# A change to a kernel

A Trainium2 kernel in raw Bass. Each change is traced through the code before it is run; then its result is given, and at the end why.

## The inputs

From the reference program:

~~~python
D_MODEL = 1024
BATCH = 1
SEQ = 256
DEPTH = 2
DEC_BATCH = 8
DEC_SEQ = 8
PAST_LEN = 2048
PAGE_SIZE = 128
N_EVEN = (DEPTH + 1) // 2
N_ODD = DEPTH // 2
RET_HEADS = 4
RET_DK = D_MODEL // 8
RET_DV = D_MODEL // 8
ML_HEADS = 4
ML_DK = D_MODEL // 8
ML_DV = D_MODEL // 8
ML_CONV = 4
HG_HEADS = 8
HG_DK = D_MODEL // 8
HG_DV = D_MODEL // 8
D_FF = 2816
N_EXPERTS = 8
TOP_K = 2
D_FF_EXPERT = 2816
RET_CHUNK = 128
ML_CHUNK = 128
HG_CHUNK = 16
ROPE_BASE = 10000.0
EPS = 1e-6
FORGET_BIAS_LO = 3.0
FORGET_BIAS_HI = 6.0
RET_W = RET_HEADS * RET_DV
ML_W = ML_HEADS * ML_DV
HG_W = HG_HEADS * HG_DV
AB_SPLITS = (RET_HEADS * RET_DK, RET_HEADS * RET_DK, RET_W, RET_W,
             ML_HEADS * ML_DK, ML_HEADS * ML_DK, ML_W, ML_W, ML_HEADS, ML_HEADS)
AB_IN = sum(AB_SPLITS)
C_SPLITS = (HG_HEADS * HG_DK, HG_HEADS * HG_DK, HG_W, HG_W)
C_IN = sum(C_SPLITS)
kernel_name = 'hybrid_retnet_mlstm_hgrn2_moe_step'
~~~

The reference program's inputs, by name, type and shape:

~~~text
x_prompt: float32 [1, 256, 1024]
x_sample: float32 [8, 8, 1024]
state_ret: float32 [1, 8, 4, 128, 128]
state_mlstm_c: float32 [1, 8, 4, 128, 128]
state_mlstm_n: float32 [1, 8, 4, 128]
state_mlstm_m: float32 [1, 8, 4]
state_conv: float32 [1, 8, 3, 1024]
state_hgrn: float32 [1, 8, 8, 128, 128]
ln_mix: float32 [2, 1024]
ln_ffn: float32 [2, 1024]
ln_final: float32 [1024]
w_in_ab: float32 [1, 1024, 4104]
b_gates_ab: float32 [1, 8]
conv_w_ab: float32 [1, 4, 1024]
conv_b_ab: float32 [1, 1024]
ret_gn: float32 [1, 512]
ml_gn: float32 [1, 512]
w_out_ab: float32 [1, 1024, 1024]
w_in_c: float32 [1, 1024, 4096]
hg_lower: float32 [2, 1024]
hg_gn: float32 [1, 1024]
w_out_c: float32 [1, 1024, 1024]
w_ffn_gate: float32 [1, 1024, 2816]
w_ffn_up: float32 [1, 1024, 2816]
w_ffn_down: float32 [1, 2816, 1024]
w_router: float32 [1, 1024, 8]
b_router: float32 [1, 8]
w_moe_gate: float32 [1, 8, 1024, 2816]
w_moe_up: float32 [1, 8, 1024, 2816]
w_moe_down: float32 [1, 8, 2816, 1024]
~~~

## The kernel

This version passes the check below. Parts that the changes do not touch are left out, as marked.

~~~python
import math
from contextlib import ExitStack
import numpy as np
import concourse.bass as bass
from concourse import mybir
F32 = mybir.dt.float32
I32 = mybir.dt.int32
F32R = mybir.dt.float32r
ALU = mybir.AluOpType
ACT = mybir.ActivationFunctionType
AX = mybir.AxisListType
P = 128
D = 1024
KD = D // P
TP = 256
NB, TS = 8, 8
SMP = NB * TS
NT = TP + SMP
BLK = [(0, 128), (128, 128), (256, 64)]
H4 = 4
HG = 8
DH = 128
# ... lines 23 to 31 left out
FC = 256
NFC = FF // FC
UNIT = 2048
DSTAGE = 2
DSPLIT = 2
NST = 3
CH = 512
NCH = 6
CHW = [CH] * 5 + [FC]
# ... lines 41 to 50 left out
GROUP = {"rq": 0, "rk": 1, "rv": 2, "rg": 3, "mq": 4, "mk": 5, "mv": 6, "mo": 7}
AB_STEPS = [(w.rstrip("0123456789"), int("0" + w.lstrip("abcdefghijklmnopqrstuvwxyz_"))) for w in """
# ... lines 53 to 65 left out
    mo2 state5 score6 finish5
    mo3 shift7 weigh6
    rg0 state6 score7 finish6 center0 center1
# ... lines 69 to 74 stand in the diff
for _name, _width in (("ident", P), ("ones", P), ("inv_d", P), ("eps", 1), ("pick", 16), ("center", P),
                      ("cos", NT), ("sin", NT), ("decay", H4 * 320), ("qdec", H4 * SMP), ("kdec", 3 * H4),
                      ("mmask", 192), ("reset", NT), ("minrow", NT), ("level", 7 * P),
# ... lines 78 to 89 left out
def constants():
# ... lines 91 to 103 left out
    half = DH // 2
# ... lines 105 to 133 left out
    put("reset", np.tile(np.where(start, 0.0, 1.0), (P, 1)))
    put("minrow", np.tile(np.where(start, -3e38, 3e38), (P, 1)))
    level = np.zeros((P, 7, P))
# ... lines 137 to 148 left out
def trunk_kernel(nc, A, O):
    with ExitStack() as ctx:
        def sb(name, shape, dt=F32):
            return ctx.enter_context(nc.sbuf_tensor(name, shape, dt))
        sems = {}
        def S(name):
            if name not in sems:
                sems[name] = ctx.enter_context(nc.semaphore(name))
            return sems[name]
        banks = [ctx.enter_context(nc.psum_tensor(f"bank{i}", [P, 512], F32)) for i in range(8)]
        base = -(-nc.sbuf_base // 32) * 32
        RING = (DSTAGE + 2 * DSPLIT) * UNIT
        ring = sb("ring", [P, RING])
        hT = sb("hT", [P, KD, NT])
        arena = sb("arena", [P, 26880])
        AT_RING, AT_HT, AT_ARENA = 0, RING, RING + KD * NT
        def parts(name, at, *shape):
            assert at % 8 == 0
            return nc.alloc_sbuf_tensor_at(name, [P, *shape], F32R, offset=base + 4 * at)
# ... lines 168 to 176 left out
        def C(name, rows=P):
            a, w = CONST[name]
            return cst[0:rows, a:a + w]
        def prow(name, k):
            return prm[:, PRM[name] + k:PRM[name] + k + 1]
        ident = C("ident")
# ... lines 183 to 185 left out
        def region(at, *shape):
            n = math.prod(shape)
            v = arena[:, at:at + n]
            if len(shape) == 1:
                return v
            if len(shape) == 2:
                return v.rearrange("p (a b) -> p a b", b=shape[1])
            return v.rearrange("p (a b c) -> p a b c", b=shape[1], c=shape[2])
# ... lines 194 to 199 stand in the diff
        VX = region(14592, NB // 2, DH)
        XC = region(15616, 4, XW)
        CV = region(17004, 2, CW)
# ... lines 203 to 205 left out
        EM = region(25072, 2, NT)
        ROW = region(25712, 3, NT)
        SQH = {"hn0": [region(15616 + NT * u if u < 6 else 20480 + NT * (u - 6), NT) for u in range(KD)],
# ... lines 209 to 217 stand in the diff
        NN = region(4224, P)
        CT = region(20256, KD, 27)
        CO = arena[0:27, 16480:16480 + D]
        CARRY = region(26672, KD, 24)
        FTH, FTL = parts("ff_hi", AT_ARENA, FT, NT), parts("ff_lo", AT_ARENA + FT * NT, FT, NT)
        NSG = 4
        SG = region(14080, NSG, NT)
# ... lines 225 to 232 stand in the diff
        AN, SL = region(6144, CH), region(6656, CH)
        AT_AT = {c: 2 * CH if c == NCH - 1 else CH * (c % 2) for c in range(NCH)}
        ATH, ATL = parts("at_hi", AT_ARENA + 7680, 2 * CH + FC), parts("at_lo", AT_ARENA + 8960, 2 * CH + FC)
# ... lines 236 to 262 left out
        step = -1
# ... lines 264 to 271 left out
        LB = small[:, 128:136]
        OMLB = small[:, 136:144]
        LBT = small[:, 144:168].rearrange("p (a b) -> p a b", b=8)
        QE = small[:, 168:296].rearrange("p (a b) -> p a b", b=SMP)
# ... lines 276 to 281 left out
        ES = C("decay")[:, 0:HG * SMP].rearrange("p (h n) -> p h n", n=SMP)
# ... lines 283 to 315 left out
        w_oc = A["w_out_c"][0].rearrange("(k p) n -> p k n", p=P)
        w_fg = A["w_ffn_gate"][0].rearrange("(k p) n -> p k n", p=P)
        w_fu = A["w_ffn_up"][0].rearrange("(k p) n -> p k n", p=P)
# ... lines 319 to 325 stand in the diff
        NDENSE = len(plan)
        place = {key: n for n, key in enumerate(plan)}
        dense_landed = [S(f"dense_landed_{s}") for s in range(DSTAGE)]
# ... lines 329 to 345 left out
        def after_fill(eng, name):
            kind, n = ticket[name]
            eng.wait_ge(filled[kind], n + 1)
        def after_empty(eng, name):
            kind, n = ticket[name]
            eng.wait_ge(emptied[kind], n + 1)
        def halves(X, j):
            m = 1 << j
            if j >= 3:
                w = X[:, :, 0:TP]
                if j == 7:
                    return w[:, :, 0:P], w[:, :, P:TP], w[:, :, P - 1:P]
                w = w.rearrange("p h (n m) -> p h n m", m=2 * m)
                return w[:, :, :, 0:m], w[:, :, :, m:2 * m], w[:, :, :, m - 1:m]
            w = X.rearrange("p h (n m) -> p (h n) m", m=2 * m)
            return w[:, :, 0:m], w[:, :, m:2 * m], w[:, :, m - 1:m]
        block = ctx.enter_context(nc.Block())
        @block.tensor
        def _(pe):
            mm = nc.tensor.matmul
            def open_bank(kind, ahead=0):
                n = count[kind] + ahead
                if n >= 4:
                    pe.wait_ge(emptied[kind], n - 3)
                return bank_of(kind, n)
            def close_bank(kind, ins, name):
                assert name not in ticket
                ticket[name] = (kind, count[kind])
                count[kind] += 1
                ins.then_inc(filled[kind], 1)
            def need_unit(*key):
                n = place[key]
                pe.wait_ge(S("dense_split"), n + 1)
                return unit_view(n, DWH), unit_view(n, DWL)
            def used_unit(key, kind, name):
                unit_read[place[key]] = (filled[kind], ticket[name][1] + 1)
# ... lines 382 to 385 left out
            def gemm_tile(w, cols, src, kind, name, ks, ready=None):
                b = open_bank(kind)
                for k in range(ks):
                    if ready is not None:
                        pe.wait_ge(S(ready), k + 1)
                    ins = product3(b[:, 0:NT], [x[:, k, cols:cols + P] for x in w], [x[:, k, :] for x in src],
                                   k == 0, k == ks - 1)
                close_bank(kind, ins, name)
            def token_tiles(w, src, key, tag):
                for i, (t0, tn) in enumerate(BLK):
                    b = open_bank("dve")
                    for k in range(KD):
                        ins = product3(b[0:tn, 0:256], [x[:, k, t0:t0 + tn] for x in src], [x[:, k, :] for x in w],
                                       k == 0, k == KD - 1)
                    close_bank("dve", ins, (tag, key[2], i))
                used_unit(key, "dve", (tag, key[2], 2))
# ... lines 402 to 405 left out
            def group_tiles(src, c, ready):
                for half in range(2):
                    key = ("ab", c, half)
# ... lines 409 to 424 left out
            def group_tokens(src, c, tag):
                for half in range(2):
                    key = ("ab", c, half)
# ... lines 428 to 455 left out
            def head_scales(tag):
                b = open_bank("act")
                for u in range(KD):
                    if tag == "hn0":
                        after_empty(pe, ("cen", u))
                    else:
                        pe.wait_ge(S("hn1_squares"), u + 1)
# ... lines 463 to 505 left out
            def weigh(b, left, probs, right, states):
# ... lines 507 to 511 left out
                for s in range(NB):
                    ins = mm(b[:, TP + s * TS:TP + (s + 1) * TS], states[:, s, :], right[:, s * TS:(s + 1) * TS],
                             start=False, stop=(s == NB - 1), skip_group_check=True)
                return ins
# ... lines 516 to 522 stand in the diff
                close_bank("dve", ins, ("num", layer, u))
                if layer == 0 and u >= H4:
                    b = open_bank("dve")
                    pe.wait_ge(S("qn"), u - H4 + 1)
                    ins = weigh(b, lambda i: ones[0:BLK[i][1], :], probs, WPS[:, u % 2, :], None)
                    close_bank("dve", ins, ("den", u))
            def state(layer, u):
# ... lines 530 to 540 left out
                pe.wait_ge(S(f"vx{layer}"), u + 1)
# ... lines 542 to 579 left out
            for name, u in AB_STEPS:
# ... lines 581 to 584 left out
                elif name in ("mq", "mk", "mo", "rg"):
                    key = ("ab", GROUP[name], u // 2)
# ... lines 587 to 589 left out
                elif name == "mv":
                    key = ("ab", GROUP[name], u)
                    token_tiles(need_unit(*key), HA, key, ("V", 0, 1))
# ... lines 593 to 630 left out
            for f in range(FT):
                key = ("ffn", f // 2, f % 2)
# ... lines 633 to 636 left out
            for m in range(KD):
                b = open_bank("dve")
                for half in range(2):
# ... lines 640 to 646 left out
                    if half == 0:
                        ins.then_inc(S("fd_half_used"), 1)
                        unit_read[place[("fd", m, 0)]] = (S("fd_half_used"), m + 1)
                close_bank("dve", ins, ("fd", m))
# ... lines 651 to 660 stand in the diff
                            at = slice(i * P, (i + 1) * P)
                            ins = mm(b[:, (2 * j + i) * P:(2 * j + i + 1) * P], K[:, h + j, at], Q[:, h + j, at],
# ... lines 663 to 722 stand in the diff
            pe.wait_ge(S("router_in"), 32)
            b = open_bank("act")
# ... lines 725 to 752 left out
            def spread():
                for g in range(2):
                    for m in range(4):
                        at = slice((4 * g + m) * P, (4 * g + m + 1) * P)
# ... lines 757 to 762 left out
            with pe.Fori(0, rounds) as it:
                def gate_up(c, q):
# ... lines 765 to 772 left out
                    ks = UNIT // n
                    for j in range(ks):
                        k = ks * q + j
                        for h in range(n // 512):
                            at = slice(h * 512, (h + 1) * 512)
# ... lines 778 to 780 left out
                def turn(c):
# ... lines 782 to 785 left out
                def down(c, r):
# ... lines 787 to 793 left out
                    for j in range(2):
                        ff = slice(AT_AT[c] + (2 * r + j) * P, AT_AT[c] + (2 * r + j + 1) * P)
                        for g in range(2):
                            at = slice(g * 512, (g + 1) * 512)
# ... lines 798 to 820 left out
        def _(sp):
# ... lines 822 to 825 left out
            def load_dense(n):
                if n >= DSTAGE:
                    sp.wait_ge(S("dense_split"), n - DSTAGE + 1)
                key, c, half = plan[n]
                v = unit_view(n, DST)
                sem = dense_landed[n % DSTAGE]
                if key == "ffn":
                    at = slice(c * FC + half * P, c * FC + half * P + P)
# ... lines 834 to 919 left out
        def _(act):
            tick = {"n": 0}
            act_step = S("act_step")
            def step(ins):
                tick["n"] += 1
                ins.then_inc(act_step, 1)
                return tick["n"]
            def take(name):
                after_fill(act, name)
                kind, n = ticket[name]
                assert kind == "act"
                return bank_of("act", n)
            def free(ins):
                ins.then_inc(emptied["act"], 1)
# ... lines 934 to 944 left out
            def split_dense():
                n = next(split, None)
                if n is None:
                    return
                act.wait_ge(dense_landed[n % DSTAGE], 32 * (n // DSTAGE + 1))
                if n >= DSPLIT:
                    act.wait_ge(*unit_read[n - DSPLIT])
                fn(unit_flat(n, DWH), unit_flat(n, DST), ACT.Copy).then_inc(S("dense_hi"), 1)
# ... lines 953 to 1032 left out
            def prompt_state(layer, u):
                b = take(("sp", layer, u))
                if u + 8 * layer >= 2:
                    act.wait_ge(S(f"sp_stored_{u % 2}"), 16 * ((u + 8 * layer) // 2))
                ins = fn(SPO[:, u % 2, :], b[:, 0:DH], ACT.Copy)
                if layer == 0 and u >= H4:
                    ins = fn(NRAW[:, u - H4, :], b[:, DH:DH + 9], ACT.Copy)
                free(ins)
                out = O["hg_p"] if layer else O["ret_p"] if u < H4 else O["mc_p"]
                after_empty(act, ("sp", layer, u))
                act.dma_start(out[0, 0, u if layer else u % H4], SPO[:, u % 2, :]).then_inc(S(f"sp_stored_{u % 2}"), 16)
# ... lines 1044 to 1122 left out
            for f in range(FT + 1):
# ... lines 1124 to 1128 left out
                if f > 0:
                    after_empty(act, ("fu", f - 1))
                    fn(FTH[:, f - 1, :], SG[:, (f - 1) % NSG, :], ACT.Copy).then_inc(S("ff_hi"), 1)
                if f < FT:
                    split_dense()
            for k in range(KD):
                split_dense()
                split_dense()
                squares("n2", lambda k: after_empty(act, ("fd", k)), (k,))
            act.wait_ge(S("lb_max"), 1)
# ... lines 1139 to 1176 stand in the diff
            root("n3")
            act.wait_ge(S("router_in"), 32)
            free(fn(LGT, take("logit_rows")[0:NE, 0:NT], ACT.Identity, bias=brt[:, 0:1]))
# ... lines 1180 to 1184 left out
            def split_high(done, p, k):
# ... lines 1186 to 1188 left out
                fn(WH[SLOT_OF[p]][:, :], STAGE[:, s, :], ACT.Copy).then_inc(S("unit_hi"), 1)
            def tokens_high(k):
                for g in range(2):
                    act.wait_ge(S("xg_full"), k + g + 1)
                    hi = XGH[:, 4 * g:4 * g + 4, :].rearrange("p k n -> p (k n)")
                    fn(hi, banks[g][:, :], ACT.Copy).then_inc(S("xg_high"), 1)
# ... lines 1195 to 1197 left out
            fn(GATE[:, :, :], GATE[:, :, :], ACT.Exp).then_inc(S("router_exp"), 1)
# ... lines 1199 to 1201 left out
            with act.Fori(0, rounds) as it:
                def silu(c):
# ... lines 1204 to 1207 left out
                    fn(SL[:, 0:n], banks[2 * (c % 2)][:, 0:n], ACT.Silu).then_inc(S("silu_done"), 1)
                def turned(c):
                    act.wait_ge(S("t_full"), it * NCH + c + 1)
                    n = CHW[c]
                    fn(ATH[:, AT_AT[c]:AT_AT[c] + n], banks[6 + c % 2][:, 0:n], ACT.Copy).then_inc(S("at_hi"), 1)
# ... lines 1213 to 1234 left out
            fn(SS[:, 0:1], C("eps"), ACT.Sqrt).then_inc(S("first_written"), 1)
            for i, (t0, tn) in enumerate(BLK):
# ... lines 1237 to 1239 left out
                fn(SS[0:tn, i:i + 1], SS[0:tn, i:i + 1], ACT.Sqrt, scale=1.0 / D, bias=C("eps", tn)).then_inc(
# ... lines 1241 to 1245 left out
        def _(dve):
# ... lines 1247 to 1249 left out
            def step(ins):
                tick["n"] += 1
                ins.then_inc(dve_step, 1)
                dve.wait_ge(dve_step, tick["n"])
            def take(name):
                after_fill(dve, name)
                kind, n = ticket[name]
                assert kind == "dve"
                return bank_of("dve", n)
            def free(ins):
                ins.then_inc(emptied["dve"], 1)
            split = iter(range(NDENSE))
            def split_dense():
                n = next(split, None)
                if n is None:
                    return
                dve.wait_ge(S("dense_hi"), n + 1)
                v.tensor_tensor(unit_flat(n, DWL), unit_flat(n, DST), unit_flat(n, DWH).bitcast(F32),
                                ALU.subtract).then_inc(S("dense_split"), 1)
# ... lines 1269 to 1309 left out
                    free(v.tensor_copy(V[0:tn, i, 512 * c:512 * (c + 1)], take((("V", 0, c), i))[0:tn, :]))
            def values(layer, c, half):
                at = 512 * c + 256 * half
                for i, (t0, tn) in enumerate(BLK):
                    free(v.tensor_copy(V[0:tn, i, at:at + 256], take((("V", layer, c), half, i))[0:tn, 0:256]))
# ... lines 1315 to 1320 left out
                step(v.tensor_tensor_scan(B_R, C("reset", H4), Z_R, 0.0, ALU.mult, ALU.add))
# ... lines 1322 to 1359 left out
            def new_states(layer, u, scale):
                slot = ST[:, u % NST]
                for g in range(2):
                    b = take(("ss", layer, u, g))
                    for s in range(4):
                        q = 4 * g + s
                        ins = v.scalar_tensor_tensor(out=slot[:, q, :], in0=slot[:, q, :], scalar=scale(q),
                                                     in1=b[:, s * DH:(s + 1) * DH], op0=ALU.mult, op1=ALU.add)
                    free(ins)
# ... lines 1369 to 1498 left out
            for f in range(FT + 1):
# ... lines 1500 to 1503 left out
                if f == FT // 2:
                    for i in range(NST):
                        dve.wait_ge(S(f"state_out_{i}"), 16 * len(range(i, KD, NST)))
                if f > 0:
                    dve.wait_ge(S("ff_hi"), f)
                    v.tensor_tensor(FTL[:, f - 1, :], SG[:, (f - 1) % NSG, :], FTH[:, f - 1, :].bitcast(F32),
                                    ALU.subtract).then_inc(S("ff_ready"), 1)
# ... lines 1511 to 1519 left out
            v.tensor_tensor(LBT[:, 1, :], bound[:, 1, :], LBT[:, 2, :], ALU.subtract).then_inc(S("lb_max"), 1)
# ... lines 1521 to 1523 left out
            step(v.tensor_tensor(LB, LBT[:, 1, :], LBT[:, 2, :], ALU.mult))
            step(v.tensor_scalar(OMLB, LB, -1.0, 1.0, ALU.mult, ALU.add))
# ... lines 1526 to 1625 stand in the diff
            projected_out("oc")
            normed("n3", "ln_ffn", 8, hT)
# ... lines 1628 to 1645 left out
            v.tensor_tensor(GATE[:, :, :], LG[:, :, :], V1[:, :].unsqueeze(2).to_broadcast([P, 3, NE]),
                            ALU.subtract).then_inc(S("router_diff"), 1)
# ... lines 1648 to 1664 left out
            v.tensor_scalar(IDX[:, :, :], ROW_OF[:, :, :], -1.0, None, ALU.add).then_inc(S("rows_known"), 1)
# ... lines 1666 to 1670 left out
            v.tensor_scalar(NIT[0:1, 0:1], RND[0:1, 3:4], float(NE), None, ALU.add).then_inc(S("rounds_known"), 1)
            def split_low(hi, p):
                s, w = STAGE_OF[p], SLOT_OF[p]
                dve.wait_ge(S("unit_hi"), hi)
                v.tensor_tensor(WL[w][:, :], STAGE[:, s, :], WH[w][:, :].bitcast(F32), ALU.subtract).then_inc(
                    S("unit_split"), 1)
            def tokens_low(k):
                for g in range(2):
                    dve.wait_ge(S("xg_high"), k + g + 1)
                    hi, lo = [X[:, 4 * g:4 * g + 4, :].rearrange("p k n -> p (k n)") for X in (XGH, XGL)]
                    v.tensor_tensor(lo, banks[g][:, :], hi.bitcast(F32), ALU.subtract).then_inc(S("xg_low"), 1)
# ... lines 1682 to 1695 left out
            with dve.Fori(0, rounds) as it:
# ... lines 1697 to 1703 left out
                def turned(c):
                    dve.wait_ge(S("at_hi"), it * NCH + c + 1)
                    at = slice(AT_AT[c], AT_AT[c] + CHW[c])
# ... lines 1707 to 1718 left out
            for i, (t0, tn) in enumerate(BLK):
                dve.wait_ge(S(f"second_in_{i}"), 16)
                dve.wait_ge(S("x_rows"), i + 1)
                for g in range(2):
                    at = slice(g * 512, (g + 1) * 512)
# ... lines 1724 to 1742 left out
        def _(pool):
# ... lines 1744 to 1754 left out
            def load_state(layer, u):
                pool.dma_start(ST[:, u % NST], src_of(layer, u).rearrange("b k v -> k b v")).then_inc(
                    S(f"state_in_{layer}_{u % NST}"), 16)
            def store_state(layer, u):
                after_empty(pool, ("ss", layer, u, 1))
                pool.dma_start(dst_of(layer, u).rearrange("b k v -> k b v"), ST[:, u % NST]).then_inc(
                    S(f"state_out_{u % NST}"), 16)
            def spread(layer, u):
                if u >= 1:
                    after_fill(pool, ("ss", layer, u - 1, 1))
                v1 = V[0:SMP, 2, u * DH:(u + 1) * DH].unsqueeze(1).to_broadcast([SMP, NB // 2, DH])
                m = C("hmask", SMP).unsqueeze(2).to_broadcast([SMP, NB // 2, DH])
                g.tensor_tensor(VX[0:SMP], v1, m, ALU.mult).then_inc(S(f"vx{layer}"), 1)
# ... lines 1768 to 1777 left out
            stored = [0] * NST
# ... lines 1779 to 1784 left out
            for name, u in AB_STEPS:
                if name in ("mq", "mk"):
                    conv_tail(4 * (GROUP[name] - 4) + u)
                elif name == "silu" and u >= 4:
                    pool.wait_ge(S("conv_silu"), u + 1)
                    g.tensor_scalar(K[:, u, :], K[:, u, :], DH ** -0.5, None, ALU.mult).then_inc(S("keys_scaled"), 1)
                elif name == "weigh":
# ... lines 1792 to 1796 left out
                    if 1 <= u <= KD - NST:
                        pool.wait_ge(S(f"state_out_{(u - 1) % NST}"), 16 * stored[(u - 1) % NST])
                        load_state(0, u - 1 + NST)
                    spread(0, u)
# ... lines 1801 to 1824 stand in the diff
                after_empty(pool, ("hn", i, 1))
                for j in range(2):
# ... lines 1827 to 1836 left out
            for s in range(NST):
                pool.wait_ge(S(f"state_out_{s}"), 16 * stored[s])
# ... lines 1839 to 1855 left out
    ins = {name[3:]: nc.dram_tensor(name, a.shape, F32, kind="ExternalInput").ap() for name, a in arrays.items()}
# ... lines 1857 to 1860 left out
~~~

## The check

Each version is built for the chip and then run in the instruction-level simulator with its race detector on. The run must end, and the outputs must be finite and agree with the reference within bounds. A version can fail by a data race, a semaphore race, a deadlock, NaN or inf, wrong values, a read of memory that it has not written, or a refusal by the build. The simulator fills memory that was never written with NaN and refuses most reads of bytes that still belong to an earlier tile.

## Change 1, to the kernel above

~~~diff
--- before.py
+++ after.py
@@ -69,6 +69,29 @@
     rg1 weigh7 center2 center3 gate0 gate1
     rg2 state7 finish7 center4 center5 gate2
     rg3 gate3 center6 n_out center7
+""".split()]
+C_GROUP = {"f": 2, "q": 0, "g": 6}
+C_STEPS = [(w.rstrip("0123456789"), int("0" + w.lstrip("abcdefghijklmnopqrstuvwxyz_"))) for w in """
+    f0 forget0 f1 forget1 f2 forget2 f3 forget3 ln0
+    q0 scan0 q1 q2 q3
+    f4 la0 f5 la1 f6 la2 f7 la3 sig1
+    q4 forget4 forget5 la4
+    q5 forget6 forget7 ln1 la5
+    q6 scan1 la6
+    q7 la7 silu1
+    v0 la8 end0 lb0 lb1
+    v1 kend0 turn0 lb2 lb3
+    v2 out0 turn1 state0 lb4
+    v3 out1 turn2 state1 lb5
+    g0 out2 lb6
+    g1 turn3 state2 lb7
+    g2 out3 lb8 end1
+    g3 state3 silug0 kend1
+    g4 turn4 gate0
+    g5 out4 turn5 state4 gate1
+    g6 out5 turn6 state5 gate2
+    g7 out6 turn7 state6 gate3 silug1
+    out7 gate4 gate5 gate6 state7 gate7
 """.split()]
 CONST = {}
 _at = 0
@@ -194,6 +217,7 @@
         Q = region(0, KD, NT)
         K = region(2560, KD, NT)
         G = region(5120, KD, NT)
+        GC = region(18176, KD, NT)
         V = region(7680, 3, D)
         ST = region(10752, NST, NB, DH)
         KN = region(13824, 2, 3, DH)
@@ -209,9 +233,9 @@
                "hn1": [region(15616 + NT * u, NT) for u in range(KD)]}
         ROT = region(13824, H4, NT)
         CUM = region(15616, KD, NT)
-        LV = [region(18176, KD, NT), region(20736, KD, NT)]
+        LV = [[region(18176 + (2 * s + i) * 4 * NT, 4, NT) for i in range(2)] for s in range(2)]
         PH = region(23296, HG, 448)
-        OH = region(20736, KD, NT)
+        OH = region(0, KD, NT)
         XN = region(0, 3, D)
         PN = region(3072, P)
         CN = region(3200, D)
@@ -225,8 +249,8 @@
         SQF = {"n1": region(15360, KD, NT), "n2": region(15360, KD, NT),
                "n3": region(7680, KD, NT)}
         HH = parts("h_hi", AT_HT, KD, NT)
-        NX2 = region(10752, KD, NT)
-        HL_A, HL_C, HL_O = parts("h_lo_a", AT_ARENA + 22064, KD, NT), parts("h_lo_c", AT_ARENA + 10752, KD, NT), \
+        NX2 = region(5120, KD, NT)
+        HL_A, HL_C, HL_O = parts("h_lo_a", AT_ARENA + 22064, KD, NT), parts("h_lo_c", AT_ARENA + 5120, KD, NT), \
             parts("h_lo_o", AT_ARENA + 20736, KD, NT)
         HN = region(4096, 3, D)
         XS, YS = region(4096, D), region(5120, D)
@@ -319,7 +343,7 @@
         w_fd = A["w_ffn_down"][0].rearrange("(k p) n -> p k n", p=P)
         AB_ORDER = [0, 1, 2, 4, 5, 6, 7, 3]
         WIDE = (0, 1, 2)
-        C_ORDER = [2, 3, 0, 1, 4, 5, 6, 7]
+        C_ORDER = [2, 0, 3, 1, 4, 5, 6, 7]
         plan = [(kind, c, half) for kind, order in (("ab", AB_ORDER), ("oab", range(2)), ("ffn", range(NFC)),
                                                     ("fd", range(KD)), ("c", C_ORDER), ("oc", range(2)))
                 for c in order for half in range(2)]
@@ -516,7 +540,7 @@
             def outputs(layer, u, probs, probs_ready, right):
                 values = lambda i: V[0:BLK[i][1], i, u * DH:(u + 1) * DH]
                 probs_ready()
-                pe.wait_ge(S(f"qe{layer}"), u + 1)
+                pe.wait_ge(S(f"qe{layer}"), u // 4 + 1 if layer else u + 1)
                 pe.wait_ge(S(f"state_in_{layer}_{u % NST}"), 16 * (u // NST + 1))
                 b = open_bank("dve")
                 ins = weigh(b, values, probs, right, ST[:, u % NST])
@@ -651,10 +675,13 @@
                 used_unit(("fd", m, 1), "dve", ("fd", m))
             rms("n2")
             HC = (HH, HL_C)
-            def same_scores():
-                pe.wait_ge(S("hgrn_k"), HG)
-                after_empty(pe, ("c", 1, 3))
-                for h in range(0, HG, 2):
+            def same_scores(s):
+                pe.wait_ge(S("hgrn_k"), 4 * s + 4)
+                if s == 0:
+                    after_empty(pe, ("c", "q", 3))
+                else:
+                    pe.wait_ge(S("q_silu"), 1)
+                for h in range(4 * s, 4 * s + 4, 2):
                     b = open_bank("dve")
                     for j in range(2):
                         for i in range(2):
@@ -663,60 +690,54 @@
                                      start=True, stop=True)
                     close_bank("dve", ins, ("diag", h))
                 b = open_bank("dve")
-                for h in range(HG):
-                    ins = mm(b[0:SMP, h * SMP:(h + 1) * SMP], K[:, h, TP:NT], Q[:, h, TP:NT], start=True, stop=True)
-                close_bank("dve", ins, ("diag", "s"))
-            def level_scores(j):
-                L = LV[j % 2]
-                pe.wait_ge(S("level_k"), 8 - j)
-                pe.wait_ge(S("level_q"), 8 - j)
+                for h in range(4):
+                    ins = mm(b[0:SMP, h * SMP:(h + 1) * SMP], K[:, 4 * s + h, TP:NT], Q[:, 4 * s + h, TP:NT],
+                             start=True, stop=True)
+                close_bank("dve", ins, ("diag", s, "s"))
+            def level_scores(s, j):
+                L = LV[s][j % 2]
+                pe.wait_ge(S(f"level_mul{s}"), 8 - j)
                 if j == 7:
-                    for g in range(2):
-                        b = open_bank("dve")
-                        for h in range(4):
-                            ins = mm(b[:, h * P:(h + 1) * P], L[:, 4 * g + h, 0:P], L[:, 4 * g + h, P:TP],
-                                     start=True, stop=True)
-                        close_bank("dve", ins, ("lv", j, g))
+                    b = open_bank("dve")
+                    for h in range(4):
+                        ins = mm(b[:, h * P:(h + 1) * P], L[:, h, 0:P], L[:, h, P:TP], start=True, stop=True)
+                    close_bank("dve", ins, ("lv", s, j))
                     return
-                for h in range(0, HG, 2):
+                for h in range(0, 4, 2):
                     b = open_bank("dve")
                     for q in range(2):
                         for i in range(2):
                             at = slice(i * P, (i + 1) * P)
                             ins = mm(b[:, (2 * q + i) * P:(2 * q + i + 1) * P], L[:, h + q, at], L[:, h + q, at],
                                      start=True, stop=True)
-                    close_bank("dve", ins, ("lv", j, h))
+                    close_bank("dve", ins, ("lv", s, j, h) if h == 0 or j < 3 else ("lv", s, j))
                 if j < 3:
                     b = open_bank("dve")
-                    for h in range(HG):
+                    for h in range(4):
                         ins = mm(b[0:SMP, h * SMP:(h + 1) * SMP], L[:, h, TP:NT], L[:, h, TP:NT], start=True, stop=True)
-                    close_bank("dve", ins, ("lv", j, "s"))
-            for c in C_ORDER:
-                for half in range(2):
-                    key = ("c", c, half)
-                    w = need_unit(*key)
-                    if c in (4, 5):
-                        token_tiles(w, HC, key, ("V", 1, c - 4))
+                    close_bank("dve", ins, ("lv", s, j))
+            for name, u in C_STEPS:
+                if name in C_GROUP:
+                    key = ("c", C_GROUP[name] + u // 4, u % 4 // 2)
+                    gemm_tile(need_unit(*key), u % 2 * P, HC, "act", ("c", name, u), KD,
+                              "n2_h" if (name, u) == C_STEPS[0] else None)
+                    if u % 2:
+                        used_unit(key, "act", ("c", name, u))
+                elif name == "v":
+                    key = ("c", 4 + u // 2, u % 2)
+                    token_tiles(need_unit(*key), HC, key, ("V", 1, u // 2))
+                elif name in ("la", "lb"):
+                    if u == 0:
+                        same_scores("ab".index(name[1]))
                     else:
-                        for j in range(2):
-                            first = c == C_ORDER[0] and half == 0 and j == 0
-                            gemm_tile(w, j * P, HC, "act", ("c", c, 2 * half + j), KD, "n2_h" if first else None)
-                        used_unit(key, "act", ("c", c, 2 * half + 1))
-                    if c >= 4:
-                        i = 2 * (c - 4) + half
-                        if i == 0:
-                            same_scores()
-                        else:
-                            level_scores(8 - i)
-            level_scores(0)
-            for u in range(HG + 1):
-                if u > 0:
-                    outputs(1, u - 1, PH[:, u - 1, :], lambda: None, Q[:, u - 1, TP:NT])
-                if u < HG:
-                    pe.wait_ge(S("hgrn_kend"), u + 1)
+                        level_scores("ab".index(name[1]), 8 - u)
+                elif name == "turn":
+                    pe.wait_ge(S("hgrn_kend"), u // 4 + 1)
                     turn_keys(1, u)
-                if u > 0:
-                    state(1, u - 1)
+                elif name == "out":
+                    outputs(1, u, PH[:, u, :], lambda: after_empty(pe, ("lv", u // 4, 0)), Q[:, u, TP:NT])
+                elif name == "state":
+                    state(1, u)
             head_scales("hn1")
             projection_out("oc", (HH, HL_O))
             rms("n3")
@@ -1139,38 +1160,54 @@
             fn(LBT[:, 0:2, :], LBT[:, 0:2, :], ACT.Exp).then_inc(S("lb_exp"), 1)
             root("n2")
             high("n2", NX2)
-            def level_exps(j):
-                act.wait_ge(S("level_diff"), 8 - j)
-                L = LV[j % 2]
+            def level_exps(s, j):
+                act.wait_ge(S(f"level_diff{s}"), 8 - j)
+                L = LV[s][j % 2]
                 cols = slice(0, TP) if j >= 3 else slice(0, NT)
-                fn(L[:, :, cols], L[:, :, cols], ACT.Exp).then_inc(S("level_exp"), 1)
-            for c in C_ORDER:
-                for half in range(2):
-                    for h in (2 * half, 2 * half + 1) if c not in (4, 5) else ():
-                        b = take(("c", c, h))
-                        if c in (2, 3):
-                            free(fn(K[:, 4 * (c - 2) + h, :], b[:, 0:NT], ACT.Sigmoid))
-                        elif c in (0, 1):
-                            free(fn(Q[:, 4 * c + h, :], b[:, 0:NT], ACT.Silu))
-                        else:
-                            free(fn(G[:, 4 * (c - 6) + h, :], b[:, 0:NT], ACT.Silu))
+                fn(L[:, :, cols], L[:, :, cols], ACT.Exp).then_inc(S(f"level_exp{s}"), 1)
+            for name, u in C_STEPS:
+                if name in C_GROUP:
+                    b = take(("c", name, u))
+                    if name == "f":
+                        free(fn(K[:, u, :], b[:, 0:NT], ACT.Sigmoid if u < 4 else ACT.Copy))
+                    elif name == "q":
+                        free(fn(Q[:, u, :], b[:, 0:NT], ACT.Silu if u < 4 else ACT.Copy))
+                    else:
+                        if u == 4:
+                            act.wait_ge(S("hgrn_kend"), 1)
+                        free(fn(GC[:, u, :], b[:, 0:NT], ACT.Copy))
+                    if u % 2:
+                        split_dense()
+                elif name == "v":
                     split_dense()
-                    if c >= 4:
-                        level_exps(7 - (2 * (c - 4) + half))
-                if c == 1:
-                    for h in range(HG):
-                        act.wait_ge(S("forget"), h + 1)
-                        fn(LV[1][:, h, :], LV[1][:, h, :], ACT.Ln).then_inc(S("forget_ln"), 1)
-            act.wait_ge(S("end_diff"), 1)
-            fn(LV[1][:, :, :], LV[1][:, :, :], ACT.Exp).then_inc(S("end_exp"), 1)
-            fn(ES[:, :, :], CUM[:, :, TP:NT], ACT.Exp).then_inc(S("end_exp"), 1)
-            for u in range(HG + 1):
-                if u < HG:
+                elif name == "sig":
+                    after_empty(act, ("c", "f", 7))
+                    fn(K[:, 4:8, :], K[:, 4:8, :], ACT.Sigmoid).then_inc(S("f_sigmoid"), 1)
+                elif name == "ln":
+                    act.wait_ge(S("forget"), 4 * u + 4)
+                    fn(LV[u][1][:, :, :], LV[u][1][:, :, :], ACT.Ln).then_inc(S("forget_ln"), 1)
+                elif name == "silu":
+                    after_empty(act, ("c", "q", 7))
+                    fn(Q[:, 4:8, :], Q[:, 4:8, :], ACT.Silu).then_inc(S("q_silu"), 1)
+                elif name == "silug":
+                    after_empty(act, ("c", "g", 4 * u + 3))
+                    at = slice(4 * u, 4 * u + 4)
+                    fn(GC[:, at, :], GC[:, at, :], ACT.Silu).then_inc(S("g_silu"), 1)
+                elif name in ("la", "lb"):
+                    if u < 8:
+                        level_exps("ab".index(name[1]), 7 - u)
+                elif name == "end":
+                    act.wait_ge(S("end_diff"), u + 1)
+                    at = slice(4 * u, 4 * u + 4)
+                    fn(LV[u][1][:, :, :], LV[u][1][:, :, :], ACT.Exp).then_inc(S("end_exp"), 1)
+                    fn(ES[:, at, :], CUM[:, at, TP:NT], ACT.Exp).then_inc(S("end_exp"), 1)
+                elif name == "turn":
                     keys(1, u, None)
-                if u > 0:
-                    prompt_state(1, u - 1)
-                    after_empty(act, ("num", 1, u - 1))
-                    fn(SQH["hn1"][u - 1], OH[:, u - 1, :], ACT.Square).then_inc(S("hn1_squares"), 1)
+                elif name == "out":
+                    after_empty(act, ("num", 1, u))
+                    fn(SQH["hn1"][u], OH[:, u, :], ACT.Square).then_inc(S("hn1_squares"), 1)
+                elif name == "state":
+                    prompt_state(1, u)
             head_roots("hn1")
             high("mix1", OH, "hn1")
             projected_out("oc", "n3")
@@ -1526,100 +1563,112 @@
             dve.wait_ge(S("stores"), 16 * 6)
             normed("n2", "ln_mix", 8, NX2, HL_C)
             def forget(h):
-                after_empty(dve, ("c", 2 + h // 4, h % 4))
-                v.tensor_scalar(LV[1][:, h, :], K[:, h, :], OMLB[:, h:h + 1], LB[:, h:h + 1], ALU.mult,
+                s, i = h // 4, h % 4
+                if s == 0:
+                    after_empty(dve, ("c", "f", h))
+                else:
+                    dve.wait_ge(S("f_sigmoid"), 1)
+                v.tensor_scalar(LV[s][1][:, i, :], K[:, h, :], OMLB[:, h:h + 1], LB[:, h:h + 1], ALU.mult,
                                 ALU.add).then_inc(S("forget"), 1)
                 dve.wait_ge(S("forget"), h + 1)
-                v.tensor_scalar(K[:, h, :], LV[1][:, h, :], -1.0, 1.0, ALU.mult, ALU.add).then_inc(S("hgrn_k"), 1)
-            def level_differences(j):
-                L = LV[j % 2]
-                ls, lt, _ = halves(L, j)
-                cs, ct, ref = halves(CUM, j)
+                v.tensor_scalar(K[:, h, :], LV[s][1][:, i, :], -1.0, 1.0, ALU.mult, ALU.add).then_inc(S("hgrn_k"), 1)
+            def of_half(X, s, j):
+                return halves(X[:, 4 * s:4 * s + 4, :], j)
+            def level_differences(s, j):
+                ls, lt, _ = halves(LV[s][j % 2], j)
+                cs, ct, ref = of_half(CUM, s, j)
                 v.tensor_tensor(lt, ct, ref.to_broadcast(list(ct.shape)), ALU.subtract)
-                v.tensor_tensor(ls, ref.to_broadcast(list(cs.shape)), cs, ALU.subtract).then_inc(S("level_diff"), 1)
-            def level_queries(j):
-                L = LV[j % 2]
-                _, lt, _ = halves(L, j)
-                _, qt, _ = halves(Q, j)
-                dve.wait_ge(S("level_exp"), 8 - j)
-                v.tensor_tensor(lt, lt, qt, ALU.mult).then_inc(S("level_q"), 1)
+                v.tensor_tensor(ls, ref.to_broadcast(list(cs.shape)), cs, ALU.subtract).then_inc(S(f"level_diff{s}"), 1)
+            def level_products(s, j):
+                ls, lt, _ = halves(LV[s][j % 2], j)
+                dve.wait_ge(S(f"level_exp{s}"), 8 - j)
+                v.tensor_tensor(lt, lt, of_half(Q, s, j)[1], ALU.mult)
+                v.tensor_tensor(ls, ls, of_half(K, s, j)[0], ALU.mult).then_inc(S(f"level_mul{s}"), 1)
             level = C("level").rearrange("p (j n) -> p j n", n=P)
-            def level_scores(j):
+            def level_scores(s, j):
                 if j == 7:
-                    for g in range(2):
-                        b = take(("lv", j, g))
-                        free(v.tensor_copy(PH[:, 4 * g:4 * g + 4, P:TP], b[:, :].rearrange("p (h n) -> p h n", n=P)))
+                    b = take(("lv", s, j))
+                    free(v.tensor_copy(PH[:, 4 * s:4 * s + 4, P:TP], b[:, :].rearrange("p (h n) -> p h n", n=P)))
                     return
-                for h in range(0, HG, 2):
-                    b = take(("lv", j, h))
+                mask = level[:, j, :].bitcast(mybir.dt.uint32).unsqueeze(1).to_broadcast([P, 2, P])
+                for h in range(0, 4, 2):
+                    b = take(("lv", s, j, h) if h == 0 or j < 3 else ("lv", s, j))
                     for q in range(2):
-                        for i in range(2):
-                            at = 0 if i == 0 else TP
-                            ins = v.copy_predicated(PH[:, h + q, at:at + P], level[:, j, :].bitcast(mybir.dt.uint32),
-                                                    b[:, (2 * q + i) * P:(2 * q + i + 1) * P])
+                        both = PH[:, 4 * s + h + q, 0:384].rearrange("p (i n) -> p i n", n=P)[:, 0:3:2, :]
+                        ins = v.copy_predicated(both, mask, b[:, 2 * q * P:2 * (q + 1) * P].rearrange("p (i n) -> p i n", n=P))
                     free(ins)
                 if j < 3:
-                    b = take(("lv", j, "s"))
-                    mask = level[0:SMP, j, 0:SMP].bitcast(mybir.dt.uint32)
-                    for h in range(HG):
-                        ins = v.copy_predicated(PH[0:SMP, h, 384:448], mask, b[0:SMP, h * SMP:(h + 1) * SMP])
+                    b = take(("lv", s, j))
+                    mask = level[0:SMP, j, 0:SMP].bitcast(mybir.dt.uint32).unsqueeze(1).to_broadcast([SMP, 4, SMP])
+                    free(v.copy_predicated(PH[0:SMP, 4 * s:4 * s + 4, 384:448], mask,
+                                           b[0:SMP, 0:4 * SMP].rearrange("p (h n) -> p h n", n=SMP)))
+            def same_scores(s):
+                for h in range(4 * s, 4 * s + 4, 2):
+                    b = take(("diag", h))
+                    for q in range(2):
+                        both = PH[:, h + q, 0:384].rearrange("p (i n) -> p i n", n=P)[:, 0:3:2, :]
+                        ins = v.tensor_tensor(both, b[:, 2 * q * P:2 * (q + 1) * P].rearrange("p (i n) -> p i n", n=P),
+                                              ident.unsqueeze(1).to_broadcast([P, 2, P]), ALU.mult)
                     free(ins)
-            def same_scores():
-                for h in range(0, HG, 2):
-                    b = take(("diag", h))
-                    bv = b[:, :].rearrange("p (h i n) -> p h i n", i=2, n=P)
-                    for q in range(2):
-                        v.tensor_tensor(PH[:, h + q, 0:P], bv[:, q, 0, :], ident, ALU.mult)
-                        ins = v.tensor_tensor(PH[:, h + q, TP:384], bv[:, q, 1, :], ident, ALU.mult)
-                    free(ins)
-                b = take(("diag", "s"))
-                free(v.tensor_tensor(PH[0:SMP, :, 384:448], b[0:SMP, :].rearrange("p (h n) -> p h n", n=SMP),
-                                     ident[0:SMP, 0:SMP].unsqueeze(1).to_broadcast([SMP, HG, SMP]), ALU.mult))
-            for c in C_ORDER:
-                for half in range(2):
-                    if c in (2, 3):
-                        for j in range(2):
-                            forget(4 * (c - 2) + 2 * half + j)
-                    if c in (4, 5):
-                        values(1, c - 4, half)
+                b = take(("diag", s, "s"))
+                free(v.tensor_tensor(PH[0:SMP, 4 * s:4 * s + 4, 384:448],
+                                     b[0:SMP, 0:4 * SMP].rearrange("p (h n) -> p h n", n=SMP),
+                                     ident[0:SMP, 0:SMP].unsqueeze(1).to_broadcast([SMP, 4, SMP]), ALU.mult))
+            for name, u in C_STEPS:
+                if name in C_GROUP:
+                    if u % 2:
+                        split_dense()
+                elif name == "v":
+                    values(1, u // 2, u % 2)
                     split_dense()
-                    if c >= 4:
-                        i = 2 * (c - 4) + half
-                        if i == 0:
-                            after_empty(dve, ("c", 1, 3))
-                        level_queries(7 - i)
-                        if i == 0:
-                            same_scores()
+                elif name == "forget":
+                    forget(u)
+                elif name == "scan":
+                    dve.wait_ge(S("forget_ln"), u + 1)
+                    for h in range(4):
+                        ins = v.tensor_tensor_scan(CUM[:, 4 * u + h, :], C("reset"), LV[u][1][:, h, :], 0.0, ALU.mult, ALU.add)
+                    step(ins)
+                    level_differences(u, 7)
+                elif name in ("la", "lb"):
+                    s = "ab".index(name[1])
+                    if u == 0:
+                        if s == 0:
+                            after_empty(dve, ("c", "q", 3))
                         else:
-                            level_scores(8 - i)
-                        if i < 7:
-                            level_differences(6 - i)
-                if c == 1:
-                    for h in range(HG):
-                        dve.wait_ge(S("forget_ln"), h + 1)
-                        ins = v.tensor_tensor_scan(CUM[:, h, :], C("reset"), LV[1][:, h, :], 0.0, ALU.mult, ALU.add)
-                    step(ins)
-                    level_differences(7)
-            end = LV[1]
-            v.tensor_tensor(end[:, :, 0:TP], CUM[:, :, TP - 1:TP].to_broadcast([P, HG, TP]), CUM[:, :, 0:TP], ALU.subtract)
-            for h in range(HG):
-                cs = CUM[:, h, TP:NT].rearrange("p (b t) -> p b t", t=TS)
-                ins = v.tensor_tensor(end[:, h, TP:NT].rearrange("p (b t) -> p b t", t=TS),
-                                      cs[:, :, TS - 1:TS].to_broadcast([P, NB, TS]), cs, ALU.subtract)
-            ins.then_inc(S("end_diff"), 1)
-            level_scores(0)
-            dve.wait_ge(S("end_exp"), 2)
-            for h in range(HG):
-                v.tensor_tensor(K[:, h, :], K[:, h, :], end[:, h, :], ALU.mult).then_inc(S("hgrn_kend"), 1)
-                v.tensor_tensor(Q[:, h, TP:NT], Q[:, h, TP:NT], ES[:, h, :], ALU.mult).then_inc(S("qe1"), 1)
-            for u in range(HG + 1):
-                if u > 0:
-                    w = u - 1
-                    free(v.tensor_copy(OH[:, w, :], take(("num", 1, w))[:, 0:NT]))
-                    dec = ES[:, w, :].rearrange("p (b t) -> p b t", t=TS)[:, :, TS - 1]
-                    new_states(1, w, lambda q: dec[:, q:q + 1])
-                    dve.wait_ge(S("hn1_squares"), w + 1)
-                    v.scalar_tensor_tensor(out=OH[:, w, :], in0=OH[:, w, :], scalar=prow("hg_gn", w), in1=G[:, w, :],
+                            dve.wait_ge(S("q_silu"), 1)
+                    if u < 8:
+                        level_products(s, 7 - u)
+                    if u < 7:
+                        if u > 0:
+                            after_fill(dve, ("lv", s, 8 - u))
+                        level_differences(s, 6 - u)
+                    if u == 0:
+                        same_scores(s)
+                    else:
+                        level_scores(s, 8 - u)
+                elif name == "end":
+                    at = slice(4 * u, 4 * u + 4)
+                    end = LV[u][1]
+                    v.tensor_tensor(end[:, :, 0:TP], CUM[:, at, TP - 1:TP].to_broadcast([P, 4, TP]), CUM[:, at, 0:TP],
+                                    ALU.subtract)
+                    cs = CUM[:, at, TP:NT].rearrange("p h (b t) -> p h b t", t=TS)
+                    v.tensor_tensor(end[:, :, TP:NT].rearrange("p h (b t) -> p h b t", t=TS),
+                                    cs[:, :, :, TS - 1:TS].to_broadcast([P, 4, NB, TS]), cs,
+                                    ALU.subtract).then_inc(S("end_diff"), 1)
+                elif name == "kend":
+                    at = slice(4 * u, 4 * u + 4)
+                    dve.wait_ge(S("end_exp"), 2 * u + 2)
+                    v.tensor_tensor(K[:, at, :], K[:, at, :], LV[u][1][:, :, :], ALU.mult).then_inc(S("hgrn_kend"), 1)
+                    v.tensor_tensor(Q[:, at, TP:NT], Q[:, at, TP:NT], ES[:, at, :], ALU.mult).then_inc(S("qe1"), 1)
+                elif name == "out":
+                    free(v.tensor_copy(OH[:, u, :], take(("num", 1, u))[:, 0:NT]))
+                elif name == "state":
+                    dec = ES[:, u, :].rearrange("p (b t) -> p b t", t=TS)[:, :, TS - 1]
+                    new_states(1, u, lambda q: dec[:, q:q + 1])
+                elif name == "gate":
+                    dve.wait_ge(S("hn1_squares"), u + 1)
+                    dve.wait_ge(S("g_silu"), u // 4 + 1)
+                    v.scalar_tensor_tensor(out=OH[:, u, :], in0=OH[:, u, :], scalar=prow("hg_gn", u), in1=GC[:, u, :],
                                            op0=ALU.mult, op1=ALU.mult).then_inc(S("gated1"), 1)
             dve.wait_ge(S("gated1"), HG)
             mix(OH, "hn1", lambda u: None, HL_O)
@@ -1801,24 +1850,21 @@
                 elif name == "state":
                     store_state(0, u)
                     stored[u % NST] += 1
-            for j in range(7, -1, -1):
-                pool.wait_ge(S("level_exp"), 8 - j)
-                ls, ks = halves(LV[j % 2], j)[0], halves(K, j)[0]
-                g.tensor_tensor(ls, ls, ks, ALU.mult).then_inc(S("level_k"), 1)
-            after_empty(pool, (("V", 1, 1), 1, 2))
-            after_fill(pool, ("c", 7, 3))
+            after_fill(pool, ("fd", KD - 1))
             for u in range(NST):
                 pool.wait_ge(S(f"state_out_{u}"), 16 * stored[u])
                 load_state(1, u)
-            for u in range(KD + 1):
-                if u < KD:
+            for name, u in C_STEPS:
+                if name == "turn":
+                    if u % 2 == 0:
+                        after_empty(pool, (("V", 1, u // 4), u % 4 // 2, 2))
                     spread(1, u)
-                if u > 0:
-                    store_state(1, u - 1)
-                    stored[(u - 1) % NST] += 1
-                    if u - 1 + NST < KD:
-                        pool.wait_ge(S(f"state_out_{(u - 1) % NST}"), 16 * stored[(u - 1) % NST])
-                        load_state(1, u - 1 + NST)
+                elif name == "out" and 1 <= u <= KD - NST:
+                    pool.wait_ge(S(f"state_out_{(u - 1) % NST}"), 16 * stored[(u - 1) % NST])
+                    load_state(1, u - 1 + NST)
+                elif name == "state":
+                    store_state(1, u)
+                    stored[u % NST] += 1
             pool.wait_ge(S("rows_written"), 16 * NZERO)
             pool.wait_ge(S("rows_known"), 1)
             for i, (t0, tn) in enumerate(BLK):
~~~

### Trace

**Step 1. Hunks in order.**
- `C_GROUP`, `C_STEPS`: one step list for all engines.
- `GC` at 18176; `LV` becomes `LV[s][i]`, four 1280-float buffers; `OH` moves to 0; `NX2` and `HL_C` move to 5120.
- `C_ORDER = [2, 0, 3, 1, 4, ...]`.
- PE: `qe1` counted per half; `same_scores(s)`, `level_scores(s, j)`; loop over `C_STEPS`.
- ACT: loop over `C_STEPS`, batched Sigmoid, Silu, Ln and Exp.
- DVE: halves, `level_products` (takes over the Pool multiply), 3-D mask copies, `end`, `kend`, `gate`.
- Pool: level multiplies removed, `load_state` earlier, loop over `C_STEPS`.

**Step 2. Arena map.** Q is 0..2560, K 2560..5120, HL_C and NX2 5120..7680, V 7680..10752, ST 10752..13824, KN to 14592, VX to 15104, CUM 15616..18176. LV[0][0] is 18176..19456, LV[0][1] to 20736, LV[1][0] to 22016, LV[1][1] to 23296, and PH runs to 26880. Intended overlaps are GC[0:4] on LV[0][0], GC[4:8] on LV[0][1], OH on Q, squares `hn1` on CUM, HL_O on LV[1]. No growth.

**Step 3. Does NX2 at 5120 destroy live FFN data?** FTH is 0..7040 and FTL 7040..14080, both read by the `fd` matmuls. DVE's `normed("n2")` needs the rms, fed by `squares("n2", ... after_empty(act, ("fd", k)))` for all eight k. The last `fd` tile has then been filled and drained. HL_C stays intact through g7: K ends at 5120 and V starts at 7680.

**Step 4. Early state loads.** Pool waits `after_fill(pool, ("fd", KD - 1))`, then `state_out_{u}` at 16*stored. ST overlaps only FTL; the Trainium skill states that matmuls complete in program order, so the last `fd` fill covers all reads. NX2 has left 10752, which was the other user.

**Step 5. Weight units.** `f0 f1` is ("c",2,0), `f2 f3` (2,1), `q0..q3` (0,0),(0,1), `f4..f7` (3,·), `q4..q7` (1,·), `v` 4 and 5, `g` 6 and 7. That is exactly the new `C_ORDER`. Splits on ACT: 4+4+4 odd-u steps plus 4 v steps, 16, equal to the old 8*2; DVE the same. Each unit's `used_unit` is set at odd u or by `token_tiles`, before the split of unit n+2 waits on it.

**Step 6. Half 0, first trips.** DVE forget0..3 raise `hgrn_k` to 4; ACT ln0 waits `forget` 4 and raises `forget_ln` to 1; scan0 waits 1, then `level_differences(0,7)` raises `level_diff0` to 1. At la0 ACT exps j=7 (`level_exp0`=1); DVE multiplies (`level_mul0`=1), writes j=6 into LV[0][0], then drains diag. PE la0 waits `hgrn_k` 4 and `("c","q",3)`, which q3 precedes. At la1 PE waits `level_mul0` 1 for j=7.

DVE now reads K, which it wrote itself in `forget`; is that ordered? `level_products` waits on `level_exp`, which follows `level_diff`, incremented by DVE after the K writes. That chain passes through ACT.

**Step 7. Middle and last trips, buffer reuse.** At la4 DVE multiplies j=3, waits `("lv",0,4)`, then writes j=2 into LV[0][0], the buffer PE just finished reading. The key exists for every j: j=7 closes it once, j from 6 to 3 at h=2, j<3 after the sample scores. At la7 DVE multiplies j=0 and drains j=1; at la8 PE waits `level_mul0` 8.

**Step 8. Can the fill wait exhaust the banks?** DVE waits for a whole level before freeing any of it. A level opens at most three banks (two plus samples for j<3). All earlier `dve` tickets were freed in earlier list steps, so four slots suffice. v takes three, freed by `values`; out and state take one and two, drained in the same list order. The frees also keep ticket order, so the counts of `emptied["dve"]` mean the same tickets.

**Step 9. Half 1.** sig1 waits `("c","f",7)`; forget4..7 wait `f_sigmoid`; ln1 waits `forget` 8; scan1 gives `level_diff1`=1 before lb0. PE's `same_scores(1)` waits `hgrn_k` 8 and `q_silu`, produced by silu1 in the q7 row. None of these steps waits on a later entry.

**Step 10. GC on LV[0].** ACT's g0 writes LV[0][0] after `take(("c","g",0))`. PE issued that tile after la8, and completion is in order, so LV[0][0] has no reader left. For g4, `act.wait_ge(S("hgrn_kend"), 1)` follows DVE's read of LV[0][1] in kend0. PE's last read there, j=1, was at la7.

**Step 11. end, kend, turn, out.** end0 overwrites LV[0][1] after DVE drained `("lv",0,1)`. ACT raises `end_exp` to 2, kend0 waits 2; half 1 waits 4. PE turn waits `hgrn_kend` 1 or 2. out0 waits `qe1` 1, issued after `values` for v0 and v1, covering heads 0 to 3; out4 waits 2, after v3. `probs_ready` waits `("lv", u // 4, 0)`, the last PH write of that half.

OH[u] overwrites Q[u]: DVE takes num u, so PE's last read of Q[u] is done; its own level products are earlier. ACT squares into CUM[u] after `after_empty(("num",1,u))`; DVE's last CUM reads (end0 before out0, end1 before out4) precede it, and ACT's own ES exp is earlier. gate waits both `hn1_squares` and `g_silu`. HL_O lands on LV[1] only after kend1 and the gates.

**Step 12. Pool.** turn1 spreads after `ss` of u=0, which PE's state0 makes using `vx1` 1 from turn0. Even turns wait the V half covering heads u and u+1. out1 reloads slot 0 with u=3 after state0; out5 loads u=7 after state4. PE out3 needs the out1 load, out7 the out5 load. One DMA per slot is in flight. The bodies of `keys`, `turn_keys` and part of `state` are left out; the turn u, state u-1 order within each half matches the old loop, and state3 now precedes turn4, which is safer for KN.

**Step 13. Operands.** `both` picks columns 0..128 and 256..384 of PH, shape [128,2,128]; the mask broadcasts to the same, and the data is 256 bank columns. Only one input is PSUM, as the skill requires of VectorE. Sample forms are [64,4,64] from 256 columns. The `end` pattern has three free dims (4,8,8), no more than the `halves` patterns already used by `tensor_tensor`. The partition dim is untouched. A zero-step mask is an operand form not settled by the printed lines.

**Step 14. Weighing.** No cycle, unordered pair or wrong index was found. The riskiest new access is GC over LV[0], closed by PE order before the g0 ticket and by `act.wait_ge(S("hgrn_kend"), 1)`. Remaining doubt lies in the unseen `keys` and SP lines and the strided predicated copy. The forecast is a pass.

Verdict before the run: it passes the check (chance of passing: 82 in 100).

### Result

The version failed with a data race.

~~~text
RaceCondition: Single-core race (core 0)
WRITE(arena) without proper synchronization with prior op READ(arena) which is DVE instruction #440, but this WRITE is only synchronized with DVE instructions through #439.
Prior Instruction I-8599 : DVE TensorScalarPtr wait:S[forget]>=4 out=[dt.float32@arena_set+3520:[[26880, 128], [1, 320]]] in=[dt.float32@arena_set+20416:[[26880, 128], [1, 320]], -1, 1] op0=AluOpType.mult reverse0=False op1=AluOpType.add reverse1=False apply_transpose=False is_tensor_scalar_addr=False is_scalar_tensor_tensor=False is_tensor_tensor_scan=False negate_second_output=False  update:S[hgrn_k]++1
Current Instruction I-7176 : ACT Activation wait:S[forget]>=4 out=[dt.float32@arena_set+19456:[[26880, 128], [1, 1280]]] in=[dt.float32@arena_set+19456:[[26880, 128], [1, 1280]], 0, 1, 0] func=ActivationFunctionType.Ln  update:S[forget_ln]++1
~~~

## Trying a fix

The current instruction is ACT's `Ln`, which writes 1280 floats from arena 19456, that is `LV[0][1]`, after waiting `forget` >= 4. The prior one is DVE #440, which reads 320 floats at 20416 = 19456 + 3 * 320, `LV[0][1][:, 3, :]`, writes K[3] at 3520 and increments `hgrn_k`. In `forget(h)` the first `tensor_scalar` raises `forget` and the second still reads that row. Count 4 therefore covers only #439, and both instructions start on the same count. The change set this off by placing `ln0` straight after `forget3` with this wait. A repair must order the Ln after the second instruction. Its own count, `hgrn_k`, does that and, through DVE's wait, also covers the first. `ln1` has the same slip on `LV[1][1]`; the shared line mends both.

~~~diff
--- before.py
+++ after.py
@@ -1185,5 +1185,5 @@
                     fn(K[:, 4:8, :], K[:, 4:8, :], ACT.Sigmoid).then_inc(S("f_sigmoid"), 1)
                 elif name == "ln":
-                    act.wait_ge(S("forget"), 4 * u + 4)
+                    act.wait_ge(S("hgrn_k"), 4 * u + 4)
                     fn(LV[u][1][:, :, :], LV[u][1][:, :, :], ACT.Ln).then_inc(S("forget_ln"), 1)
                 elif name == "silu":
~~~

`hgrn_k` reaches 4 after `forget3` and 8 after `forget7`, each time once the last read of the buffer has completed, so both Ln writes become ordered. DVE needs nothing from an Ln before it raises the count that this Ln waits for, so no cycle arises, and no space is added. PE already waits on the same counts. The remaining risk is a second fault that this early one hid, chiefly the zero-step mask operands or a left-out line of `keys` or `state`. Chance of passing: 82 in 100.

The patched version failed with a data race.

~~~text
RaceCondition: Single-core race (core 0)
WRITE(arena) without proper synchronization with prior op WRITE(arena) which is DVE instruction #468, but this WRITE is only synchronized with DVE instructions through #467.
Prior Instruction I-8643 : DVE CopyPredicated wait:S[filled_for_dve]>=109 out=[dt.float32@arena_set+23296:[[26880, 128], [256, 2], [1, 128]]] in=[dt.uint32@cst_set+4317:[[4673, 128], [0, 2], [1, 128]], dt.float32@bank4_set:[[512, 128], [1, 256]]] 
Current Instruction I-8657 : DVE CopyPredicated wait:S[filled_for_dve]>=111 out=[dt.float32@arena_set+23296:[[26880, 128], [256, 2], [1, 128]]] in=[dt.uint32@cst_set+4189:[[4673, 128], [0, 2], [1, 128]], dt.float32@bank6_set:[[512, 128], [1, 256]]] 
~~~

### A second try, on top of the first

The run got past the Ln, so the first fault is gone; another, later in the program, now shows. Both instructions copy into `PH[:, 0]` (23296), with masks one level apart. Counting DVE instructions from #440 puts #468 at the first copy of `level_scores(0, 6)`; the current one is level 5's. #467 ends `level_differences(0, 4)`, and at `la3` the `level_exp0` chain reaches only that far. The old levels used four banks, so refilling a bank proved its previous copy done. Half levels use two, so fills 109 and 111 have no such tie: the latter's `open_bank` needs only 107 frees. Three-bank levels share the gap, as do both halves and the sample columns. A repair must order DVE behind the preceding level's copies before any copy; a wait for that level's final free does so, and its ticket `("lv", s, j + 1)` always exists.

~~~diff
--- before.py
+++ after.py
@@ -1591,4 +1591,5 @@
                     free(v.tensor_copy(PH[:, 4 * s:4 * s + 4, P:TP], b[:, :].rearrange("p (h n) -> p h n", n=P)))
                     return
+                after_empty(dve, ("lv", s, j + 1))
                 mask = level[:, j, :].bitcast(mybir.dt.uint32).unsqueeze(1).to_broadcast([P, 2, P])
                 for h in range(0, 4, 2):
~~~

The awaited free sits on the last copy of the preceding level, so it covers that level's prompt and sample writes. DVE issued it one list step earlier and it depends on nothing later, so the wait cannot deadlock; no increment or bank count changes. The diagonal writes lie further back and are already ordered through `level_exp`. The `end`, `kend`, `out` and `gate` accesses have waits that close their chains. Left-out bodies and a value error remain the main risk. Chance of passing: 82 in 100.

The patched version passed the check.

The run confirms both orderings in the simulator; the patched version was not run on a chip. It cures both faults, but DVE now waits for its own copies before each level below 7. "before any copy" is too strong: `lb2` waits for level 7, which writes only `P:TP`. "One list step earlier" fails there too: `v1 kend0 turn0` intervene. "The old levels used four banks" holds for 6 to 3; level 7 used two, lower levels five.

## Why change 1 failed

Ln works in place, so the wait that releases it has to cover the last reader of those bytes, directly or through other waits, and not only their producer. Before the change the wait was on `forget` too. Its cover was likely indirect: DVE ran `split_dense()` after `forget(7)`, PE needed that unit, and ACT had taken later tiles.

For the second fault the rule is that one DVE instruction does not order the completion of the next one's write behind its own; a wait or an explicit drain has to show it. Besides the bank reuse, the old step ran `level_scores(8 - i)` before `level_differences(6 - i)`, so the next exponential, released by the differences, also followed the copies. The change put the differences first and lost that cover.

On a chip the Ln race is a hazard too: the Trainium skill calls unsynchronised concurrent access by independent engines real. A read after the Ln would give K = 1 − ln f; whether timing would hide it was not run.

The trace in hindsight. Step 6 went wrong. It set "`hgrn_k` to 4" beside "ACT ln0 waits `forget` 4" and never asked who still reads LV[0][1] at that point. Step 9 repeated it for ln1, and step 14's finding of no unordered pair missed both.

Step 7 checked the reuse of the LV buffers against PE, but not DVE's successive writes to PH. The differences now precede the scores, and the halved levels open fewer banks, so neither the exponential chain nor bank reuse orders the copies of adjacent levels such as those at la2 and la3. Step 14's finding of no unordered pair missed these as well. Where enough other `dve` tiles lie between two level steps, as before lb4, the bank waits do cover them. Step 8 counted the same tickets, but only for deadlock. The patched version waits for the preceding level's last free.

To carry over. When an in-place write on one engine is released by a producer's semaphore, list every reader of those bytes and check that the wait covers the last reader, directly or through other waits, and not only the producer. When steps are reordered, split or batched, recheck which increment or bank reuse used to cover an earlier operation indirectly, writes of the same engine included.
